# A change to a kernel

A Trainium2 kernel in Tile for eight cores. Each change is traced through the code before it is run; then its result is given, and at the end why.

## The inputs

From the reference program:

~~~python
D_MODEL = 1024
BATCH = 1
SEQ = 1024
DEPTH = 2
GRID_W = 64
CTX_LEN = 256
N_MIXERS = 2
EPS = 1e-6
D_RNN = 1024
RG_BLOCKS = 8
RG_BLOCK = D_RNN // RG_BLOCKS
CONV_W = 4
CONV_LEFT = 2
RG_C = 8.0
DA_HEADS = 8
DA_HEAD_DIM = D_MODEL // DA_HEADS // 2
ROPE_THETA = 10000.0
Q_BLOCK = 128
N_EXPERTS = 32
N_GROUPS = 4
EXPERTS_PER_GROUP = N_EXPERTS // N_GROUPS
TOP_K = 2
D_EXPERT = 512
MOE_BLOCK = 128
kernel_name = 'hybrid_rglru_diffattn_groupmoe_block'
_drawn_inputs = setup_float32
def setup_float32(seed: int = 0) -> dict:
    key = jax.random.key(0)
    ks = iter(jax.random.split(key, 40))
    f32 = jnp.float32
    nrm = lambda shape, sc: jax.random.normal(next(ks), shape, f32) * sc
    n_rg = (DEPTH + N_MIXERS - 1) // N_MIXERS
    n_da = DEPTH // N_MIXERS
    D = D_MODEL
    a8 = jax.random.uniform(next(ks), (n_rg, 2, D_RNN), f32, 0.9, 0.999)
    p = a8 ** (1.0 / RG_C)
    rg_lambda = jnp.log(p) - jnp.log1p(-p)
    return {
        'x': nrm((BATCH, SEQ, D), 1.0),
        'c': nrm((BATCH, D), 1.0),
        'ctx': nrm((BATCH, CTX_LEN, D), 1.0),
        'c_ctx': nrm((D,), 1.0),
        'w_mod': nrm((DEPTH, D, 6 * D), 0.5 * D ** -0.5),
        'b_mod': nrm((DEPTH, 6 * D), 0.02),
        'norm1_g': 1.0 + nrm((DEPTH, D), 0.05),
        'norm2_g': 1.0 + nrm((DEPTH, D), 0.05),
        'rg_w_in': nrm((n_rg, D, 2 * D_RNN), D ** -0.5),
        'rg_conv_w': nrm((n_rg, CONV_W, D_RNN), CONV_W ** -0.5),
        'rg_conv_b': nrm((n_rg, D_RNN), 0.02),
        'rg_gate_a_w': nrm((n_rg, 2, RG_BLOCKS, RG_BLOCK, RG_BLOCK), RG_BLOCK ** -0.5),
        'rg_gate_a_b': nrm((n_rg, 2, D_RNN), 0.02),
        'rg_gate_x_w': nrm((n_rg, 2, RG_BLOCKS, RG_BLOCK, RG_BLOCK), RG_BLOCK ** -0.5),
        'rg_gate_x_b': nrm((n_rg, 2, D_RNN), 0.02),
        'rg_lambda': rg_lambda,
        'rg_w_out': nrm((n_rg, D_RNN, D), D_RNN ** -0.5),
        'da_w_qkv': nrm((n_da, D, 3 * D), D ** -0.5),
        'da_lambda': nrm((n_da, 4, DA_HEAD_DIM), 0.1),
        'da_subln_g': 1.0 + nrm((n_da, 2 * DA_HEAD_DIM), 0.05),
        'da_w_o': nrm((n_da, D, D), D ** -0.5),
        'router_w': nrm((D, N_EXPERTS), D ** -0.5),
        'router_bias': nrm((N_EXPERTS,), 0.01),
        'moe_w_gate': nrm((DEPTH, N_EXPERTS, D, D_EXPERT), D ** -0.5),
        'moe_w_up': nrm((DEPTH, N_EXPERTS, D, D_EXPERT), D ** -0.5),
        'moe_w_down': nrm((DEPTH, N_EXPERTS, D_EXPERT, D), D_EXPERT ** -0.5),
        'final_g': 1.0 + nrm((D,), 0.05),
    }
def setup_float32(seed=0):
    import zlib
    import numpy as np
    out = dict(_drawn_inputs(seed))
    spreads = {}
    factors = {'rg_gate_a_b': 6.961, 'rg_gate_x_b': 4.724, 'da_subln_g': 4.146}
    for name, (base, spread) in spreads.items():
        noise = np.random.default_rng([zlib.crc32(name.encode()), seed]).standard_normal(out[name].shape)
        drawn = base * np.exp(spread * noise) if base else spread * noise
        out[name] = __import__('jax').numpy.asarray(drawn.astype(out[name].dtype))
    for name, factor in factors.items():
        out[name] = (out[name] * factor).astype(out[name].dtype)
    return out
def setup_inputs():
    return {k: jnp.asarray(v).astype(jnp.bfloat16) for k, v in setup_float32(0).items()}
~~~

## The kernel

This version passes the check below. Parts that the changes do not touch are left out, as marked.

~~~python
import math
import numpy as np
import ml_dtypes
import concourse.bass as bass
from concourse import mybir
BF = mybir.dt.bfloat16
F = mybir.dt.float32
HF = mybir.dt.float16
U32 = mybir.dt.uint32
I32 = mybir.dt.int32
A = mybir.ActivationFunctionType
O = mybir.AluOpType
X = mybir.AxisListType.X
RG = [list(range(8))]
R8 = ("core_a", "core_b", "hbm")
EPS = 1e-6
NB = 4
WS = 128 * NB - 1
NBX = 2
WX = 128 * NBX - 1
NW = 1 + -(-(1280 - WS) // WX)
def input_shard_spec():
    return {
        "w_mod": (None, None, R8),
        "b_mod": (None, R8),
        "rg_conv_w": (None, None, R8),
        "rg_conv_b": (None, R8),
        "rg_gate_a_w": (None, None, R8, None, None),
        "rg_gate_x_w": (None, None, R8, None, None),
        "rg_gate_a_b": (None, None, R8),
        "rg_gate_x_b": (None, None, R8),
        "rg_lambda": (None, None, R8),
    }
def rope_np():
    t = np.arange(1024)
    inv = 1.0 / (10000.0 ** (np.arange(16, dtype=np.float32) / 16))
    ang = np.stack([t // 64, t % 64], -1).astype(np.float32)[:, :, None] * inv
    ang = np.broadcast_to(ang[:, :, None, :], (1024, 2, 2, 16)).reshape(1024, 64)
    c, s = np.cos(ang).T, np.sin(ang).T
    cs = np.concatenate([np.concatenate([c, c], 0), np.concatenate([s, s], 0)], 1)
    rot = np.zeros((128, 128), np.float32)
    for d in range(128):
        b, o = d // 32, d % 32
        if o < 16:
            rot[b * 32 + o + 16, d] = -1.0
        else:
            rot[b * 32 + o - 16, d] = 1.0
    return cs, rot
def kernel(tc, ins, outs):
    nc = tc.nc
    pid = nc.partition_id()
    bf = ml_dtypes.bfloat16
    V, S, G, T = nc.vector, nc.scalar, nc.gpsimd, nc.tensor
    ident_np = np.eye(128, dtype=np.float32)
    tri_np = np.triu(np.ones((128, 128), np.float32))
    cs_np, rot_np = rope_np()
    cb = nc.inline_tensor(np.concatenate([ident_np, tri_np, np.ones((128, 128), np.float32), rot_np], 1).astype(bf), name="cbf")
    cf = nc.inline_tensor(ident_np, name="cidf")
    ccs = nc.inline_tensor(cs_np.astype(bf), name="crope")
    p_i = np.arange(128, dtype=np.float32)
    cols = [np.stack([r * 160 + p_i, np.ones(128)], 1) for r in range(8)]
    cols += [np.stack([(g * 4 + p_i // 32) * 160 + 128 + p_i % 32, np.ones(128)], 1) for g in range(2)]
    cols += [np.stack([r * 128 + p_i, np.ones(128)], 1) for r in range(8)]
    sh_np = np.zeros((128, 224), np.float32)
    sh_np[np.arange(32), 96 + np.arange(32)] = 1.0
    ch_np = np.concatenate([np.broadcast_to(np.where(np.arange(512) < WS, np.arange(1, 513), -1).astype(np.float32)[None], (128, 512))] + cols + [sh_np], 1)
    chf = nc.inline_tensor(ch_np.astype(np.float16), name="chf")
    cm_np = np.zeros((128, 128), np.float32)
    cm_np[:, 0:32] = np.arange(32)[None]
    cm_np[:, 86] = EPS
    cm_np[:, 87] = 1.0
    cm_np[:, 99] = -0.5
    cm_np[:, 101:100 + NW] = (WS + np.arange(NW - 1) * WX)[None]
    cm_np[0:32, 88] = 1.0
    cmf = nc.inline_tensor(cm_np, name="cmf")
    oz_np = np.zeros((64, 1280), np.float32)
    oz_np[0] = 1.0
    ozc = nc.inline_tensor(oz_np.astype(bf), name="ozc")
    htab = [nc.dram_tensor("htab0", [1280, 1024], BF), nc.dram_tensor("htab1", [1024, 1024], BF)]
    yt_ = [nc.dram_tensor("ytab%d" % h, [1280, 512], BF) for h in range(2)]
    ytab = [[t_[:] for t_ in yt_], [t_[0:1024, :] for t_ in yt_]]
    def exch(outap, inap, kind, pat):
        with tc.collective(replica_groups=RG, shared_outs=[outap], sems=1) as cc:
            inc = cc.remote_dma_broadcast_einops(outap, inap, remote_sem=cc.sems[0], **{kind: pat})
            cc.wait_inc(cc.sems[0], inc, acquire=[outap])
    def pools(stack, **kw):
        g = tc.tile_pool(**kw)
        p = g.__enter__()
        stack.append(g)
        return p
    st = []
    P = pools(st, name="P", bufs=1)
    cbt = P.tile([128, 512], BF, name="cbt")
    nc.sync.dma_start(out=cbt[:], in_=cb[:])
    identb, trib, onesb, rotb = (cbt[:, i * 128:(i + 1) * 128] for i in range(4))
    identf = P.tile([128, 128], F, name="identf")
    ch = P.tile([128, 772], HF, name="ch")
    dmy = P.tile([128, 2], F, name="dmy")
    cm = P.tile([128, 128], F, name="cm")
    iota512 = ch[:, 0:512]
    shf = ch[:, 548:772]
    iota32 = cm[:, 0:32]
    epst = cm[:, 86:87]
    vecT = P.tile([128, 96], F, name="vecT")
    mod = [P.tile([128, 48, 2], F, name="mod%d" % l) for l in range(2)]
    xo = P.tile([128, 8, 160], F, name="xo")
    rw = P.tile([128, 8, 32], BF, name="rw")
    rbias = P.tile([128, 32], BF, name="rbias")
    W0s, E_s = [], []
    EE_s = []
    EE = pools(EE_s, name="EE", bufs=1)
    Ep = pools(E_s, name="E", bufs=1, side="right")
    EPs = []
    PS = pools(EPs, name="PSE", bufs=2, space=bass.MemoryType.PSUM)
    EN = mybir.EngineType
    rows = Ep.tile([28, 128], BF, name="rows")
    rows2 = Ep.tile([53, 128], BF, name="rows2")
    onesf = Ep.tile([128, 128], F, name="onesf")
    upad = Ep.tile([128, 1286], BF, name="upad")
# ... lines 120 to 122 left out
    lv = Ep.tile([128, 4, 64], BF, name="lv")
    wmod = [EE.tile([128, 8, 768], BF, name="wmod", bufs=2) for _ in range(2)]
    xT = Ep.tile([128, 8, 1280], BF, name="xT", tag="xT")
    ssq = Ep.tile([128, 10], F, name="ssq")
    win = Ep.tile([128, 8, 256], BF, name="win")
    gw = Ep.tile([128, 4, 128], BF, name="gw")
    wout = Ep.tile([128, 8, 1024], BF, name="wout")
    zr = Ep.tile([128, 512], BF, name="zr")
    G.memset(zr[:], 0.0)
    xt_ = {}
    def load_mod(l):
        nc.sync.dma_start(out=wmod[l][:], in_=ins["w_mod"][l].rearrange("(k p) f -> p k f", p=128))
    def load_win(h):
        nc.sync.dma_start(out=win[:, :, h * 128:h * 128 + 128], in_=ins["rg_w_in"][0].rearrange("(k p) f -> p k f", p=128)[:, :, bass.ds(pid * 128 + 1024 * h, 128)])
    def load_x(t):
        xt_[t] = EE.tile([128, 1024], BF, name="xt", bufs=8)
        nc.sync.dma_start(out=xt_[t][:], in_=ins["x"][0, t * 128:(t + 1) * 128, :] if t < 8 else ins["ctx"][0, (t - 8) * 128:(t - 7) * 128, :])
    def proc_x(t, act):
        tp = PS.tile([128, 8, 128], BF, name="tpx", tag="tp")
        for k in range(8):
            T.transpose(tp[:, k, :], xt_[t][:, k * 128:(k + 1) * 128], identb)
        V.tensor_copy(xT[:, :, t * 128:(t + 1) * 128], tp[:])
        sq = EE.tile([128, 1024], BF, name="sq", bufs=2)
        if act:
            S.activation(sq[:], xt_[t][:], A.Square, accum_out=ssq[:, t:t + 1])
        else:
            V.scalar_tensor_tensor(sq[:], xt_[t][:], 1.0, xt_[t][:], op0=O.mult, op1=O.mult, accum_out=ssq[:, t:t + 1])
    CH = [(0, 512), (512, 512), (1024, 256)]
# ... lines 151 to 170 left out
    S.dma_start(out=lv[:], in_=ins["da_lambda"][:].broadcast_to([128, 4, 64]))
    S.dma_start(out=cm[:], in_=cmf[:])
    S.dma_start(out=identf[:], in_=cf[:])
    for t in (8, 9, 0, 1):
# ... lines 175 to 185 left out
    vps = PS.tile([128, 28], BF, name="vps", tag="tp")
# ... lines 187 to 192 left out
    sc_f = Ep.tile([128, 16], F, name="sc_f")
    S.activation(sc_f[:], cv, A.Silu)
    hl = Ep.tile([128, 8, 4], BF, name="hl")
# ... lines 196 to 199 left out
    sp4 = Ep.tile([128, 6], F, name="sp4")
    ls, sgl = vecT[:, 82:86], vecT[:, 86:87]
    vps2 = PS.tile([128, 53], BF, name="vps2", tag="tp")
# ... lines 203 to 205 left out
    lp = Ep.tile([128, 2, 64], F, name="lp")
    V.tensor_tensor(lp[:, 0], lv[:, 0], lv[:, 1], op=O.mult)
    V.tensor_tensor(lp[:, 1], lv[:, 2], lv[:, 3], op=O.mult)
    V.tensor_reduce(ls[:, 0:2], lp[:], axis=X, op=O.add)
    S.activation(sp4[:, 0:2], lamT, A.Exp, scale=-1.0)
    S.activation(ls[:, 0:2], ls[:, 0:2], A.Exp)
    S.activation(sp4[:, 0:2], sp4[:, 0:2], A.Ln, bias=1.0)
    gabh = Ep.tile([128, 4], F, name="gabh")
    V.tensor_scalar(gabh[:, 0:2], gab, 0.5, None, op0=O.mult)
    V.tensor_scalar(gabh[:, 2:4], gxb, 0.5, None, op0=O.mult)
    dg = Ep.tile([128, 4, 128], BF, name="dg")
# ... lines 217 to 219 left out
    def adaln(l):
        mp = PS.tile([128, 12, 2, 2], F, name="mp", tag="mm", bufs=4)
        for q in range(6):
            for k in range(8):
                T.matmul(mp[:, q].rearrange("p a b -> p (a b)"), wmod[l][:, k, q * 128:(q + 1) * 128], hl[:, k, :], start=(k == 0), stop=(k == 7))
        mown = Ep.tile([128, 6, 2], F, name="mown", bufs=2)
        V.tensor_tensor(mown[:], mp[:, 0:6, 0, :], bmodT[:, l * 6:(l + 1) * 6].unsqueeze(2).broadcast_to([128, 6, 2]), op=O.add)
        V.tensor_tensor(mown[:], mown[:], mp[:, 0:6, 1, :], op=O.add)
        exch(mod[l][:].rearrange("p (r q) c -> p r (q c)", r=8), mown[:].rearrange("p q c -> p (q c)"), "repeat", "R p f -> S p R f")
    def mv(l, m, cond):
        return mod[l][:, m * 8:(m + 1) * 8, cond]
    def gsc(pool, l, m, gv, cond, nm):
        t = pool.tile([128, 8], F, name=nm)
        V.scalar_tensor_tensor(t[:], mv(l, m, cond), 1.0, gv[:, l * 8:(l + 1) * 8], op0=O.add, op1=O.mult)
        return t
# ... lines 235 to 256 left out
    wsc = [Ep.tile([128, 8, 256], BF, name="wsc%d" % c, tag="wsc%d" % c) for c in range(2)]
    shl = Ep.tile([128, 8, 4], BF, name="shl")
# ... lines 259 to 270 left out
    rsc = Ep.tile([128, 10], F, name="rsc")
# ... lines 272 to 275 left out
    rstd = Ep.tile([128, 1280], F, name="rstd", tag="rq")
    dgr = EE.tile([128, 10, 128], F, name="dgr")
    bp = PS.tile([128, 2, 4], F, name="bp", tag="bp", bufs=1)
    bia0 = Ep.tile([128, 2, 2], F, name="bia0")
    bia = Ep.tile([128, 2, 2], F, name="bia")
    def shift_bias(yu):
        for k in range(8):
            T.matmul(bp[:, yu, :], win[:, k, yu * 128:(yu + 1) * 128], shl[:, k, :], start=(k == 0), stop=(k == 7))
        V.tensor_copy(bia0[:, yu], bp[:, yu, 0:2])
        V.tensor_tensor(bia[:, yu], bia0[:, yu], bp[:, yu, 2:4], op=O.add)
    def diag_rstd(ci):
        o, n = CH[ci]
        t0, tn = o // 128, n // 128
        V.tensor_tensor(dgr[:, t0:t0 + tn], identf[:].unsqueeze(1).broadcast_to([128, tn, 128]), rsc[:, t0:t0 + tn].unsqueeze(2).broadcast_to([128, tn, 128]), op=O.mult)
    def row_rstd(ci):
        o, n = CH[ci]
        t0, tn = o // 128, n // 128
        rp = PS.tile([128, 512], F, name="rps", tag="tp")
        T.matmul(rp[:, 0:n], onesf[:], dgr[:, t0:t0 + tn].rearrange("p t c -> p (t c)"), start=True, stop=True)
        S.copy(rstd[:, o:o + n], rp[:, 0:n])
    uoff = [2, 514, 1029]
    ysb = Ep.tile([128, 1280], F, name="ysb")
    def proj(yu, ci):
        o, n = CH[ci]
        c = 1 if ci == 2 else 0
        mp = PS.tile([128, 512], F, name="yups", tag="mm", bufs=4)
        for k in range(8):
            T.matmul(mp[:, 0:n], wsc[c][:, k, yu * 128:(yu + 1) * 128], xT[:, k, o:o + n], start=(k == 0), stop=(k == 7))
        return mp
    def unnorm(yu, ci, mp):
        o, n = CH[ci]
        c = 1 if ci == 2 else 0
        V.tensor_tensor(ysb[:, o:o + n], mp[:, 0:n], rstd[:, o:o + n], op=O.mult)
        if yu:
            S.activation(upad[:, uoff[ci]:uoff[ci] + n], ysb[:, o:o + n], A.Identity, bias=bia[:, 1, c:c + 1])
    uc = Ep.tile([128, 1280], BF, name="uc")
    def conv(ci):
        o, n = CH[ci]
        mp = PS.tile([128, 512], F, name="cps", tag="mm", bufs=4)
        for k in range(4):
            a = uoff[ci] - 2 + k
            T.matmul(mp[:, 0:n], dg[:, k, :], upad[:, a:a + n], start=(k == 0), stop=(k == 3))
        S.activation(uc[:, o:o + n], mp[:, 0:n], A.Identity, bias=convb)
# ... lines 319 to 341 left out
    wg0 = W0.tile([128, 4, 8, 512], BF, name="wg0")
    wu0 = W0.tile([128, 4, 8, 512], BF, name="wu0")
    wd0 = W0.tile([128, 4, 4, 1024], BF, name="wd0")
    def load_w(w, j, l, src):
        return nc.sync.dma_start(out=w[:, j], in_=src[l, bass.ds(pid + 8 * j, 1)].rearrange("o (k p) f -> p (o k) f", p=128))
    wl = []
    def chain(i):
        if len(wl) >= 2:
            tc.add_manual_dep(i.ins, wl[-2].ins.name, mybir.DependencyInfo(mybir.DependencyClass.Sync, mybir.DependencyReason.DATA), reason="at most two large loads in flight")
        wl.append(i)
# ... lines 352 to 358 left out
    trs = [None, Ep.tile([128, 1280], F, name="tr1")]
    tis = [Ep.tile([128, 1280], F, name="ti%d" % d) for d in range(2)]
    ats = [None, Ep.tile([128, 1280], F, name="at1")]
    def gate(gi, d, tt):
        for ci in ((2, 0, 1), (2, 1, 0))[d]:
            o, n = CH[ci]
            mp = PS.tile([128, 512], F, name="gps", tag="mm", bufs=4)
            T.matmul(mp[:, 0:n], gw[:, gi * 2 + d, :], uc[:, o:o + n], start=True, stop=True)
            S.activation(tt[:, o:o + n], mp[:, 0:n], A.Tanh, bias=gabh[:, gi * 2 + d:gi * 2 + d + 1], scale=0.5)
    def decay(d):
        S.activation(ats[d][:], trs[d][:], A.Exp, bias=sp4[:, 4 + d:5 + d], scale=sp4[:, 4 + d:5 + d])
        S.activation(trs[d][:], trs[d][:], A.Tanh, bias=sp4[:, 2 + d:3 + d], scale=sp4[:, 2 + d:3 + d])
    def gated(d):
        V.scalar_tensor_tensor(tis[d][:], tis[d][:], 1.0, uc[:], op0=O.add, op1=O.mult)
# ... lines 373 to 376 left out
    big = Ep.tile([128, 4, 1280], F, name="hbig", tag="xT")
# ... lines 378 to 388 left out
    zT = Ep.tile([128, 8, 160], BF, name="zT", tag="wsc0")
    yg = Ep.tile([128, 1280], BF, name="yg", tag="rq")
# ... lines 391 to 408 left out
    for i, (o, n) in enumerate(parts):
        V.tensor_tensor_scan(h0[:, o:o + n], at[:, o:o + n], b[:, o:o + n], prev, O.mult, O.add)
        prev = h0[:, o + n - 1:o + n]
        E_ = V if i == 2 else G
# ... lines 413 to 416 left out
    zo = Ep.tile([128, 8, 160], BF, name="zo", tag="wsc1")
    def warm(psp, tag, bufs, w, r, cnt, wp=None):
        if wp is None:
            wp = psp.tile([128, 512], F, name="warm", tag=tag, bufs=bufs)
        n_ = int(np.prod(r.shape[1:]))
        o_ = wp[:, 0:n_] if len(r.shape) == 2 else wp[:, 0:n_].rearrange("p (a b) -> p a b", b=r.shape[-1])
        for _ in range(cnt):
            T.matmul(o_, w, r, start=True, stop=True)
    warm(PS, "mm", 4, onesb, zT[:, 4:7].rearrange("p s t -> p (s t)"), 9)
    front.__exit__(None, None, None)
    exch(zo[:], zT[:], "rearrange", "R p S f -> S p R f")
    SEG = [(0, 128, 0), (128, 32, 1)]
    wqkv = P.tile([128, 8, 3, 128], BF, name="wqkv")
    rope = P.tile([128, 2, 1024], BF, name="rope")
    def mid0(t):
        for w in (wqkv[0:1, 0, 0, 0:1], rope[0:1, 0, 0:1]):
            G.tensor_copy(w, t)
        for i in range(3):
            nc.sync.dma_start(out=wqkv[:, :, i, :], in_=ins["da_w_qkv"][0].rearrange("(k p) f -> p k f", p=128)[:, :, bass.ds(pid * 128 + 1024 * i, 128)])
        nc.sync.dma_start(out=rope[:], in_=ccs[:].rearrange("p (a t) -> p a t", a=2))
    def residual(op_fn, l, m, segs, pool, psp, tag, bufs, pre, nxt=None):
        n = segs[-1][0] + segs[-1][1]
        rp = psp.tile([128, 160], F, name="rp", tag=tag, bufs=bufs)
# ... lines 440 to 443 left out
        for kk in range(10):
            if kk < 8:
                op = op_fn(kk)
            if kk >= 2:
                T.matmul(rp[:, 0:n], onesb, sqs[kk - 2][:, 0:n], start=(kk == 2), stop=(kk == 9))
            if kk < 8:
                for (o, nn, c) in segs:
                    V.scalar_tensor_tensor(xo[:, kk, o:o + nn], op[:, o:o + nn], mv(l, m, c)[:, kk:kk + 1], xo[:, kk, o:o + nn], op0=O.mult, op1=O.add)
                sqs.append(pool.tile([128, 160], BF, name="rsq", bufs=4))
                S.activation(sqs[kk][:, 0:n], xo[:, kk, 0:n], A.Square)
        order.__exit__(None, None, None)
        rs = P.tile([128, 160], F, name="rs", bufs=1)
        S.activation(rs[:, 0:n], rp[:, 0:n], A.Sqrt, bias=epst, scale=1.0 / 1024)
        ri = P.tile([128, 160], F, name="ri", bufs=1)
# ... lines 458 to 461 left out
    def mm_out(w, z, n, psp, tag, bufs):
        def fn(kk):
            op = psp.tile([128, 160], F, name="ops", tag=tag[kk % len(tag)], bufs=bufs)
            for k in range(8):
                T.matmul(op[:, 0:n], w[:, k, kk * 128:(kk + 1) * 128], z[:, k, 0:n], start=(k == 0), stop=(k == 7))
            return op
        return fn
    def normmod(pool, rs, l, mshift, gv, segs, h):
        n = segs[-1][0] + segs[-1][1]
        t1 = pool.tile([128, 8, 160], F, name="nm_t1", tag="nm_t1")
# ... lines 472 to 486 left out
    def last(comb, pool, psp, pre):
        ft = pool.tile([128, 8, 128], BF, name="ft", tag="sgm0")
        fr = pool.tile([128, 2, 512], BF, name="fr", tag="sgm1")
        fall = pool.tile([128, 2, 8, 512], BF, name="fall", tag="hT")
        fst = pool.tile([128, 2], F, name="fst")
        frs = pool.tile([128, 2], BF, name="frs")
        falls = pool.tile([128, 8, 2], BF, name="falls")
        rst = pool.tile([128, 8], F, name="rst")
        S.activation(dmy[:, 0:1], pre, A.Sqrt, bias=epst, scale=0.0)
        with tc.collective(replica_groups=RG, shared_outs=[fall[:], falls[:]], sems=3) as cc:
            rp = psp.tile([128, 160], F, name="rp", tag="up0")
            incs = [None] * 3
            for kk in range(8):
# ... lines 500 to 503 left out
                sq = pool.tile([128, 128], BF, name="fsq", bufs=2)
                S.activation(sq[:], xo[:, kk, 0:128], A.Square)
                T.matmul(rp[:, 0:1], sq[:], onesb[:, 0:1], start=(kk == 0), stop=(kk == 7))
                if kk % 4 == 0:
                    tp = psp.tile([128, 512], BF, name="ftp", tag="up1")
# ... lines 509 to 531 left out
    def moe(l, rs, wg, wu, wd, side, mid=None):
# ... lines 533 to 539 left out
        M = pools(ms, name="M%d" % l, bufs=1, side=side)
        PM = pools(ms, name="PM%d" % l, bufs=1, space=bass.MemoryType.PSUM)
        gps = [PM.tile([128, 512], F, name="gp%d" % i) for i in range(2)]
        ups = [PM.tile([128, 512], F, name="up%d" % i) for i in range(2)]
        yps = [PM.tile([128, 512], F, name="yq%d" % i) for i in range(2)]
        M2 = pools(m2s, name="MA%d" % l, bufs=1, side=side)
        h2 = M2.tile([128, 8, 160], F, name="h2f")
        h2b = M2.tile([128, 8, 128 * ns], BF, name="h2b")
        h2l = M2.tile([128, 8, 128 * ns], BF, name="h2l")
# ... lines 549 to 556 left out
        rowsb = M2.tile([128, 2, 1024], BF, name="rowsb")
        for si, (o, nn, c) in reversed(list(enumerate(segs))):
            tp = PM.tile([128, 8, 128], BF, name="tpr", tag="ty", bufs=2)
# ... lines 560 to 562 left out
        infa = M.tile([128, 8, 96], BF, name="infa")
        nw = ns + 1
        tab = htab[l][:].rearrange("(r t) f -> r t f", r=8)
        lg = PM.tile([128, 2, 32], F, name="lg", tag="ty", bufs=2)
        sg = M.tile([128, 2, 32], F, name="sg")
        ss = M.tile([128, 2, 32], F, name="ss")
        g8 = M.tile([128, 2, 4, 8], F, name="g8")
        gs4 = M.tile([128, 2, 4], F, name="gs4")
        gm = M.tile([128, 2], F, name="gm")
        m8 = M.tile([128, 2, 8], F, name="m8")
        e8 = M.tile([128, 2, 8], U32, name="e8")
        e8f = M.tile([128, 2, 2], F, name="e8f")
        oh = M.tile([128, 2, 2, 32], F, name="oh")
        msk = M.tile([128, 2, 32], BF, name="msk")
        info = M.tile([128, 3, 32], BF, name="info")
        with tc.collective(replica_groups=RG, shared_outs=[htab[l][:], infa[:]], sems=ns + 2) as cc:
            incs = [None, None]
            def send(si, f0, f1, sem):
                o, nn, c = segs[si]
                return cc.remote_dma_broadcast_einops(tab[:, o:o + nn, f0:f1], rowsb[0:nn, si, f0:f1], remote_sem=sem, repeat="R p f -> S R p f")
# ... lines 583 to 594 left out
            V.tensor_tensor(gs4[:, w_], g8[:, w_, :, 0], g8[:, w_, :, 1], op=O.add)
            V.tensor_reduce(gm[:, w_], gs4[:, w_], axis=X, op=O.max)
            V.tensor_tensor(gs4[:, w_], gs4[:, w_], gm[:, w_].unsqueeze(2).broadcast_to([128, ns, 4]), op=O.is_lt)
            V.scalar_tensor_tensor(ss[:, w_].rearrange("p s (g e) -> p (s g) e", g=4), gs4[:, w_].rearrange("p s g -> p (s g)").unsqueeze(2).broadcast_to([128, 4 * ns, 8]),
                                   -1e30, ss[:, w_].rearrange("p s (g e) -> p (s g) e", g=4), op0=O.mult, op1=O.add)
# ... lines 600 to 607 left out
            if ctx:
                V.scalar_tensor_tensor(msk[:, 1], oh[:, 1, 0], 1.0, oh[:, 1, 1], op0=O.mult, op1=O.add)
                V.tensor_scalar(msk[:, 1], msk[:, 1], cm[:, 88:89], None, op0=O.mult)
            cps = PM.tile([128, 3, 32], F, name="cps", tag="ty", bufs=2)
            T.matmul(cps[:, 0, :], trib, msk[:, 0, :], start=True, stop=True)
            T.matmul(cps[:, ns, :], onesb, msk[:, 0, :], start=True, stop=not ctx)
            if ctx:
                T.matmul(cps[:, ns, :], onesb, msk[:, 1, :], start=False, stop=True)
                T.matmul(cps[:, 1, :], onesb, msk[:, 0, :], start=True, stop=False)
                T.matmul(cps[:, 1, :], trib, msk[:, 1, :], start=False, stop=True)
            V.tensor_tensor(info[:, w_], cps[:, w_], msk[:, w_], op=O.mult)
# ... lines 619 to 629 left out
        w32 = M.tile([128, 2, 32], F, name="w32")
        w8 = M.tile([128, 2, 8], F, name="w8")
        w8b = M.tile([128, 2, 8], BF, name="w8b")
        wsum = M.tile([128, 2], F, name="wsum")
        V.tensor_tensor(w32[:, w_], oh[:, w_, 0], oh[:, w_, 1], op=O.add)
        V.tensor_tensor(w32[:, w_], w32[:, w_], sg[:, w_], op=O.mult)
        for si in range(ns):
            V.tensor_reduce(w8[:, si], w32[:, si].rearrange("p (g c) -> p c g", c=8), axis=X, op=O.add)
        V.tensor_reduce(wsum[:, w_], w8[:, w_], axis=X, op=O.add)
        V.reciprocal(wsum[:, w_], wsum[:, w_])
        V.tensor_tensor(w8b[:, w_], w8[:, w_], wsum[:, w_].unsqueeze(2).broadcast_to([128, ns, 8]), op=O.mult)
        ordered = tc.manual_schedule(engines={mybir.EngineType.DVE, mybir.EngineType.PE})
        ordered.__enter__()
        sel = M.tile([128, 8, nw, 4], F, name="sel")
        V.tensor_copy(sel[:], infa[:, :, 0:32 * nw].rearrange("p r (w j c) -> p r w j c", w=nw, c=8)[:, :, :, :, bass.ds(pid, 1)].rearrange("p r w j o -> p r w (j o)"))
        cnt = M.tile([128, 4, 8], F, name="cnt")
        V.tensor_copy(cnt[:], sel[:, :, ns, :].rearrange("p r j -> p j r"))
        inc = M.tile([128, 4, 8], F, name="inc")
        V.tensor_tensor_scan(inc[:].rearrange("p j r -> p (j r)"), cm[:, 87:88].broadcast_to([128, 32]), cnt[:].rearrange("p j r -> p (j r)"), 0.0, O.mult, O.add)
        exc = M.tile([128, 8, 4], F, name="exc")
        V.tensor_tensor(exc[:], inc[:].rearrange("p j r -> p r j"), cnt[:].rearrange("p j r -> p r j"), op=O.subtract)
        code = sel[:, :, 0:ns, :]
        pos = M.tile([128, nt, 4], F, name="pos")
        V.tensor_tensor(pos[:].rearrange("p (r w) j -> p r w j", w=ns), code, exc[:].unsqueeze(2).broadcast_to([128, 8, ns, 4]), op=O.add)
        pj = M.tile([128, nt, 4], F, name="pj")
        V.scalar_tensor_tensor(pj[:].rearrange("p (r w) j -> p r (w j)", w=ns), code.rearrange("p r w j -> p r (w j)"), 0.5, pos[:].rearrange("p (r w) j -> p r (w j)", w=ns), op0=O.is_gt, op1=O.mult)
        nt2 = 10 if ctx else 8
        def pack(src, nm):
            col = M.tile([128, nt2], F, name=nm)
            sv = src[:].rearrange("p (r w) j -> p r w j", w=ns)
            V.tensor_reduce(col[:, 0:8], sv[:, :, 0, :], axis=X, op=O.add)
            if ctx:
                cx = M.tile([128, 8], HF, name=nm + "c")
                with nc.allow_low_precision("slot numbers up to 1280 are exact in fp16"):
                    V.tensor_reduce(cx[:], sv[:, :, 1, :], axis=X, op=O.add)
                cp = PM.tile([128, 2], F, name=nm + "p", tag="ty", bufs=2)
                for q in range(4):
                    T.matmul(cp[:], shf[:, 96 - 32 * q:224 - 32 * q], cx[:].rearrange("p (g q) -> p q g", q=4)[:, q], start=(q == 0), stop=(q == 3))
                V.tensor_copy(col[:, 8:10], cp[:])
            return col
        slot = pack(pj, "slot")
        tcol = ch[:, 512:532] if ctx else ch[:, 532:548]
        big = M3.tile([128, 16, 1024], BF, name="big", tag="big")
        xgT = big[:, 0:8, :]
        hT = M3.tile([128, 4, 2048], BF, name="hT", tag="hT")
        yT = M3.tile([128, 8, 1024], BF, name="yT")
        sgms = [M3.tile([128, 512], F, name="sgm%d" % i) for i in range(2)]
        for t_ in gps + ups + yps + sgms:
            tc.keep_in_program_order(S.activation(t_[:], iota512, A.Copy, scale=0.0))
        def gather(gcol, b):
            xg = big[:, 8 + b]
            G.indirect_dma_start(out=xg, out_offset=None, in_=htab[l][:], in_offset=bass.IndirectOffsetOnAxis(ap=gcol, axis=0))
            return xg
        PEe, DVe = mybir.EngineType.PE, mybir.EngineType.DVE
        def onehot(col, w, nm):
            ips = PM.tile([128, 4, 2], F, name=nm, tag="ty", bufs=2)
            for t in range(nt2):
                oht = M.tile([128, 512], HF, name="oht", bufs=4)
                V.tensor_scalar(oht[:, 0:128 * w], iota512[:, 0:128 * w], col[:, t:t + 1], None, op0=O.is_equal)
                for j in range(w):
                    T.matmul(ips[:, j, :], oht[:, j * 128:(j + 1) * 128], tcol[:, 2 * t:2 * t + 2], start=(t == 0 and j == 0), stop=(t == nt2 - 1 and j == w - 1))
            isb = M.tile([128, 4, 2], F, name="isb", bufs=2)
            gi = M.tile([128, 4], U32, name="gi" + nm)
            V.tensor_copy(gi[:, 0:w], ips[:, 0:w, 0])
            V.tensor_copy(isb[:, 0:w], ips[:, 0:w])
            return isb, gi
        def scat_rows(isb, w, nm):
            tf = M.tile([128, 4], F, name="tf", bufs=2)
            V.tensor_scalar(tf[:, 0:w], isb[:, 0:w, 1], -8192.0, 8192.0, op0=O.mult, op1=O.add)
            V.tensor_tensor(tf[:, 0:w], tf[:, 0:w], isb[:, 0:w, 0], op=O.add)
            sci = M.tile([128, 4], U32, name="sci" + nm)
            V.tensor_copy(sci[:, 0:w], tf[:, 0:w])
            return sci
        def index(col, w, nm):
            isb, gi = onehot(col, w, nm)
            return gi, scat_rows(isb, w, nm)
        cti = M.tile([128, 16], I32, name="cti")
        def extents(base, nm, ws=WS):
            en = M.tile([128, 5], F, name="en" + nm)
            nn_ = M.tile([128, 4], F, name="nn" + nm)
            zz = M.tile([128, 4], F, name="zz" + nm)
            ci = M.tile([128, 8], I32, name="ci" + nm)
            V.memset(en[:, 0:1], 0.0)
            if base is None:
                V.tensor_scalar(en[:, 1:5], inc[:, :, 7], float(ws), None, op0=O.min)
            else:
                V.tensor_scalar(en[:, 1:5], inc[:, :, 7], base, 0.0, op0=O.subtract, op1=O.max)
                V.tensor_scalar(en[:, 1:5], en[:, 1:5], float(ws), None, op0=O.min)
            V.tensor_tensor(nn_[:], en[:, 1:5], en[:, 0:4], op=O.subtract)
            V.tensor_scalar(zz[:], nn_[:], 0.5, float(ws), op0=O.is_lt, op1=O.mult)
            V.tensor_scalar(ci[:, 0:4], nn_[:], 1.0, None, op0=O.max)
            V.tensor_tensor(ci[:, 4:8], en[:, 0:4], zz[:], op=O.max)
            return ci
        why = "clamped to the window above"
        def offs(ci, ety):
            return nc.values_load_multi_w_load_instructions(ci[0:1, 4:8], engines=(ety,), min_val=0, max_val=512, skip_runtime_bounds_check_because=why)[1]
        def regs(ci, eng, ety):
            nv = nc.values_load_multi_w_load_instructions(ci[0:1, 0:4], engines=(ety,), min_val=1, max_val=512, skip_runtime_bounds_check_because=why)[1]
            sr = [eng.shape_register(j) for j in range(4)]
            eng.move_shape(sr, [[(1, v)] for v in nv])
            return sr
        isb1, gi = onehot(slot, NB, "ips")
        xg = [gather(gi[:, j:j + 1], j) for j in range(NB)]
        ci1 = extents(None, "1")
        tot = M.tile([128, 2], I32, name="tot")
        V.tensor_copy(tot[:, 0:1], inc[:, 3, 7:8])
        wn = M.tile([128, NW], F, name="wn")
        wc = M.tile([128, 1], F, name="wc")
        V.tensor_scalar(wn[:], cm[:, 100:100 + NW], inc[:, 3, 7:8], None, op0=O.is_lt)
        V.tensor_reduce(wc[:], wn[:], axis=X, op=O.add)
        V.tensor_copy(tot[:, 1:2], wc[:])
        sci = scat_rows(isb1, NB, "1")
        V.memset(xgT[:, :, 512:1024], 0.0)
        V.memset(yT[:, :, 0:512], 0.0)
        dw = M.tile([128, 8, 160], BF, name="dw")
        for si, (o, nn, c) in enumerate(segs):
            G.tensor_tensor(dw[0:nn, :, o:o + nn], identb[0:nn, 0:nn].unsqueeze(1).broadcast_to([nn, 8, nn]), w8b[0:nn, si].unsqueeze(2).broadcast_to([nn, 8, nn]), op=O.mult)
        ordered.__exit__(None, None, None)
        def xe(j):
            return big[:, 8 + 4 * ((j - 1) % 2):12 + 4 * ((j - 1) % 2), :].rearrange("p a (b c) -> p (a b) c", c=512) if j else xgT[:, :, 0:512]
        def take(j, dv, gv):
            V.tensor_copy(xe(j)[:, :, 0:256], xgT[:, :, bass.ds(dv[j], 256)])
            G.tensor_copy(xe(j)[:, :, 256:512], xgT[:, :, bass.ds(gv[j] + 256, 256)])
        def gateup(j, sr, ar, then=None):
            for f in range(4):
                gp, up = gps[f % 2], ups[f % 2]
                for w, ps in ((wg, gp), (wu, up)):
                    for k in range(8):
                        T.matmul(ps[:].shape_from_register(sr[j]), w[:, j, k, f * 128:(f + 1) * 128], xe(j)[:, k, :].shape_from_register(sr[j]), start=(k == 0), stop=(k == 7))
                sgm = sgms[f % 2]
                S.activation(sgm[:].shape_from_register(ar[j]), gp[:].shape_from_register(ar[j]), A.Silu)
                V.tensor_tensor(hT[:, f, j * 512:(j + 1) * 512], sgm[:], up[:], op=O.mult)
                if then is not None:
                    then(f)
        def down(j, c, sr, cr, yp, act):
            for f in range(4):
                T.matmul(yp[:].shape_from_register(sr[j]), wd[:, j, f, c * 128:(c + 1) * 128], hT[:, f, j * 512:(j + 1) * 512].shape_from_register(sr[j]), start=(f == 0), stop=(f == 3))
            (S.copy if act else V.tensor_copy)(yT[:, c, bass.ds(cr[act][j], 512)], yp[:])
        def flat(ap):
            return ap.rearrange("p o f -> p (o f)")
        scat = [[], []]
        def rows_out(h, sc, loop=False):
            for b in range(NBX if loop else NB):
                tp = PM.tile([128, 4, 128], BF, name="tpy", tag="ty", bufs=2)
                for c in range(4):
                    T.transpose(tp[:, c, :], yT[:, 4 * h + c, b * 128:(b + 1) * 128], identb)
                yr = M3.tile([128, 512], BF, name="yr", tag="yrx" if loop else "yr", bufs=2 if loop else 4)
                (S.copy if b % 2 else V.tensor_copy)(yr[:], tp[:].rearrange("p a b -> p (a b)"))
                sc_ = G.indirect_dma_start(out=ytab[l][h], out_offset=bass.IndirectOffsetOnAxis(ap=sc[:, b:b + 1], axis=0), in_=yr[:], in_offset=None, oob_is_err=False)
                if not loop:
                    for o_ in scat[h]:
                        tc.declare_no_dep(sc_.ins, o_.ins.name, reason="the blocks' rows are disjoint")
                    scat[h].append(sc_)
        ACe, POe = mybir.EngineType.Activation, mybir.EngineType.Pool
        nov = nc.values_load(tot[0:1, 0:1], min_val=0, max_val=1280, skip_runtime_bounds_check_because="at most every token")
        with tc.If(nov > WS):
            nwin = nc.values_load(tot[0:1, 1:2], min_val=1, max_val=NW, skip_runtime_bounds_check_because="one for the first window and one for each later window that is reached")
            with tc.For_i(1, nwin) as it:
                wsl = M.tile([128, nt2], F, name="wsl")
                V.tensor_scalar(wsl[:], slot[:], cm[:, bass.ds(it + 100, 1)], None, op0=O.subtract)
                V.scalar_tensor_tensor(wsl[:], wsl[:], WX + 0.5, wsl[:], op0=O.is_lt, op1=O.mult)
                g3, s3 = index(wsl, NBX, "ips3")
                ci3 = extents(cm[:, bass.ds(it + 100, 1)], "3", WX)
                for b in range(NBX):
                    xw = gather(g3[:, b:b + 1], 4 + b)
                    tp = PM.tile([128, 8, 128], BF, name="tpg", tag="ty", bufs=2)
                    for k in range(8):
                        T.transpose(tp[:, k, :], xw[:, k * 128:(k + 1) * 128], identb)
                    V.tensor_copy(xgT[:, :, b * 128:(b + 1) * 128], tp[:])
                with tc.For_i(0, 4) as jx:
                    nx = nc.values_load(ci3[0:1, bass.ds(jx, 1)], engines=(PEe,), min_val=1, max_val=512, skip_runtime_bounds_check_because=why)
                    ox = nc.values_load(ci3[0:1, bass.ds(jx + 4, 1)], engines=(DVe,), min_val=0, max_val=512, skip_runtime_bounds_check_because=why)
                    sx = T.shape_register(4)
                    T.move_shape([sx], [[(1, nx)]])
                    V.tensor_copy(xe(1), xgT[:, :, bass.ds(ox, 512)])
                    with tc.For_i(0, 4) as fx:
                        for w, ps in ((wg, gps[0]), (wu, ups[0])):
                            for k in range(8):
                                T.matmul(ps[:].shape_from_register(sx), flat(w[:, bass.ds(jx, 1), k, bass.ds(fx * 128, 128)]), xe(1)[:, k, :].shape_from_register(sx), start=(k == 0), stop=(k == 7))
                        S.activation(sgms[0][:], gps[0][:], A.Silu)
                        V.tensor_tensor(flat(hT[:, bass.ds(fx, 1), 0:512]), sgms[0][:], ups[0][:], op=O.mult)
                    with tc.For_i(0, 8) as cx:
                        for f in range(4):
                            T.matmul(yps[0][:].shape_from_register(sx), flat(wd[:, bass.ds(jx, 1), f, bass.ds(cx * 128, 128)]), hT[:, f, 0:512].shape_from_register(sx), start=(f == 0), stop=(f == 3))
                        V.tensor_copy(flat(yT[:, bass.ds(cx, 1), bass.ds(ox, 512)]), yps[0][:])
                for h in range(2):
                    rows_out(h, s3, True)
        S.activation(dmy[:, 0:1], identf[:, 0:1], A.Silu, scale=0.0)
        flow = tc.manual_schedule(engines={PEe, DVe, ACe, POe})
        flow.__enter__()
        pr = regs(ci1, T, PEe)
        cr = offs(ci1, DVe), offs(ci1, ACe)
        ar = regs(ci1, S, ACe)
        gr = offs(ci1, POe)
        warm(PM, "", 1, onesb, cbt[:], 3, gps[0])
        for b in range(NB):
            tp = PM.tile([128, 8, 128], BF, name="tpg", tag="ty", bufs=2)
            for k in range(8):
                T.transpose(tp[:, k, :], xg[b][:, k * 128:(k + 1) * 128], identb)
            bs = slice(b * 128, (b + 1) * 128)
            V.tensor_copy(xgT[:, 0:4, bs], tp[:, 0:4])
            S.copy(xgT[:, 4:8, bs], tp[:, 4:8])
        for j in (1, 2):
            take(j, cr[0], gr)
        for j in range(4):
            def early(f):
                if j == 2 and f == 0:
                    take(3, cr[0], gr)
                for c in ((0,), (1, 2), (3,), (4, 5))[f] if j else ():
                    down(j - 1, c, pr, cr, yps[c % 2], 1)
            gateup(j, pr, ar, early)
            if j == 0 and mid:
                mid(hT[0:1, 0, 0:1])
        ybk = yps + gps + ups
        nd = [0]
        def downs(j, cs):
            for c in cs:
                down(j, c, pr, cr, ybk[nd[0] % 6], nd[0] % 2)
                nd[0] += 1
        downs(3, range(4))
        downs(0, (6, 7))
        rows_out(0, sci)
        yb = M3.tile([128, 2, 8, 1024], BF, name="yb", tag="big")
        with tc.collective(replica_groups=RG, shared_outs=[yb[:]], sems=2) as cc:
            ri = []
            for h in range(2):
                if h:
                    for j in (1, 2):
                        downs(j, (6, 7))
                    downs(3, range(4, 8))
                    rows_out(1, sci)
                yv = ytab[l][h].rearrange("(s t) f -> s t f", s=8)
                ri.append(sum(cc.remote_dma_broadcast_einops(yb[0:nn, si, :, h * 512:(h + 1) * 512], yv[:, o:o + nn, :], remote_sem=cc.sems[h], rearrange="R S p f -> S p R f")
                              for si, (o, nn, c) in enumerate(segs)))
            flow.__exit__(None, None, None)
            warm(PM, "mm", 1, onesb, hT[:, 3, 1536:2048], 8, gps[0])
            for h in range(2):
                cc.wait_inc(cc.sems[h], ri[h], acquire=[yb[0:nn, si, :, h * 512:(h + 1) * 512] for si, (o, nn, c) in enumerate(segs)])
        def comb(kd):
            tg = ("ty", "yq0", "ty", "yq1")[kd % 4]
            op = PM.tile([128, 160], F, name="cmb", tag=tg, bufs=2 if tg == "ty" else 1)
            for si, (o, nn, c) in enumerate(segs):
                for r in range(8):
                    T.matmul(op[:, o:o + nn], yb[0:nn, si, r, kd * 128:(kd + 1) * 128], dw[0:nn, r, o:o + nn], start=(r == 0), stop=(r == 7))
            return op
        if ctx:
            rs2 = residual(comb, l, 5, segs, M, PM, "up0", 1, hT[:, 3, 2047:2048])
        else:
            rs2 = last(comb, M3, PM, hT[:, 3, 2047:2048])
        for g in reversed(m3s):
            g.__exit__(None, None, None)
        for g in reversed(ms):
            g.__exit__(None, None, None)
        return rs2
    rs = residual(mm_out(wout, zo, 160, PS, ("mm",), 4), 0, 2, SEG, Ep, PS, "rp", 1, zT[:, 7, 0:1], A.Sigmoid)
    for g in reversed(EPs):
        g.__exit__(None, None, None)
    for g in reversed(E_s):
        g.__exit__(None, None, None)
    rs = moe(0, rs, wg0, wu0, wd0, "right", mid0)
    for g in reversed(W0s):
        g.__exit__(None, None, None)
    W1bs = []
    W1b = pools(W1bs, name="W1b", bufs=1, side="right")
    wg1 = W1b.tile([128, 4, 8, 512], BF, name="wg1")
    wu1 = W1b.tile([128, 4, 8, 512], BF, name="wu1")
    wd1 = W1b.tile([128, 4, 4, 1024], BF, name="wd1")
    at_s = []
    Ap = pools(at_s, name="A", bufs=1)
    PA = pools(at_s, name="PA", bufs=1, space=bass.MemoryType.PSUM)
    wo = Ap.tile([128, 8, 1024], BF, name="wo")
    h1 = Ap.tile([128, 8, 160], BF, name="h1")
    hT = Ap.tile([128, 2, 8, 4, 160], BF, name="hTall")
    normmod(Ap, rs, 1, 0, n1g, SEG, h1)
    with tc.collective(replica_groups=RG, shared_outs=[hT[:, 0], hT[:, 1]], sems=2) as cc:
        ri = [cc.remote_dma_broadcast_einops(hT[:, h].rearrange("p r k t -> p r (k t)"), h1[:, 4 * h:4 * h + 4].rearrange("p k t -> p (k t)"), remote_sem=cc.sems[h], repeat="R p f -> S p R f") for h in range(2)]
        for h in range(2):
            cc.wait_inc(cc.sems[h], ri[h], acquire=[hT[:, h]])
    G.tensor_copy(wo[0:1, 0, 0:1], hT[0:1, 1, 0, 0, 0:1])
    nc.sync.dma_start(out=wo[:], in_=ins["da_w_o"][0].rearrange("(k p) f -> p k f", p=128))
    qb = Ap.tile([128, 1024], BF, name="qb")
    kb = Ap.tile([128, 1024], BF, name="kb")
    qA = [Ap.tile([128, 1024], BF, name="qA%d" % i) for i in range(2)]
    kA = [Ap.tile([128, 1280], BF, name="kA%d" % i) for i in range(2)]
    zm = [Ap.tile([128, 128], BF, name="zm%d" % i, bufs=1) for i in range(4)]
    vt = Ap.tile([128, 10, 136], BF, name="vt")
# ... lines 916 to 922 left out
    KQ2 = [PA.tile([128, 2, 512], F, name="qkps", tag="s", bufs=2) for _ in range(2)]
    KQ = [KQ2[q // 2][:, q % 2] for q in range(4)]
    CV = PA.tile([128, 4, 128], F, name="cvps", tag="st", bufs=2)
    VV = [PA.tile([128, 4, 128], F, name="vvps", tag="o", bufs=2) for _ in range(2)]
    def qkv_v(h, v2):
        for t in range(4):
            for k in range(4):
                T.matmul(VV[v2][:, t, :], hT[:, h, v2 * 4 + t, k, 0:128], wqkv[:, 4 * h + k, 2, :], start=(h == 0 and t == 0 and k == 0), stop=(h == 1 and t == 3 and k == 3))
    def qkv_c(h, hc):
        for k in range(4):
            for t in range(2):
                T.matmul(CV[:, t, :], wqkv[:, 4 * h + k, 1, :], hc[:, t, k, :], start=(h == 0 and k == 0 and t == 0), stop=False)
            for t in range(2):
                T.matmul(CV[:, 2 + t, :], hc[:, t, k, :], wqkv[:, 4 * h + k, 2, :], start=False, stop=(h == 1 and k == 3 and t == 1))
    warm(PA, "o", 2, onesb, h1[:, 0:3].rearrange("p k t -> p (k t)"), 11)
    for h in range(2):
        hc = Ap.tile([128, 2, 4, 128], BF, name="hc", bufs=2)
# ... lines 940 to 952 left out
    for q4 in range(4):
        dst, fA, isq, o = (kb, kA, False, q4 * 512) if q4 < 2 else (qb, qA, True, (q4 - 2) * 512)
        mp = KQ[q4]
        rp = PA.tile([128, 512], F, name="rotps", tag="st", bufs=2)
# ... lines 957 to 959 left out
        t1 = Ap.tile([128, 512], F, name="rt1", bufs=2)
        t2 = Ap.tile([128, 512], F, name="rt2", bufs=2)
# ... lines 962 to 972 left out
    ofa = Ap.tile([128, 8, 128], F, name="ofa", tag="nm_t1")
    s2 = Ap.tile([128, 8], F, name="s2")
    oT = Ap.tile([128, 8, 128], BF, name="oT")
    KC = [(0, 512), (512, 512), (1024, 256)]
    sps, mxs, pTs, ops_, rcs, of1s = {}, {}, {}, {}, {}, {}
    NQ = 8
    BL = [(i, b0, bn) for i in range(2) for b0, bn in ((0, 4), (4, 4), (8, 2))]
    def qsl(p):
        return slice(p * 128, (p + 1) * 128)
    def a_s(p, c):
        o, n = KC[c]
        sps[p] = PA.tile([128, 2, 512], F, name="sps", tag="s", bufs=2)
        for i in (1, 0):
            own = slice(64 * i, 64 * i + 64)
            T.matmul(sps[p][:, 1 - i, 0:n], qA[i][own, qsl(p)], kA[i][own, o:o + n], start=True, stop=True)
        if c == 0:
            mxs[p] = Ap.tile([128, 2, 4], F, name="mx", bufs=2)
        V.tensor_reduce(mxs[p][:, :, c], sps[p][:, :, 0:n], axis=X, op=O.max)
        if c == 2:
            V.tensor_reduce(zm[p % 4][:, 0:128:64], mxs[p][:, :, 0:3], axis=X, op=O.max, negate=True)
    def a_r(p):
        T.matmul(sps[p][:, 1, 256:384], zm[p % 4][:], identb, start=True, stop=True)
        for i in range(2):
            r0 = 64 - 64 * i
            S.copy(qA[i][r0:r0 + 1, qsl(p)], sps[p][r0:r0 + 1, 1, 256:384])
    def a_t(p, j):
        i, b0, bn = BL[j]
        if j % 3 == 0:
            pTs[p, i] = Ap.tile([128, 10, 128], BF, name="pT", bufs=3)
        sp = PA.tile([128, 4, 128], F, name="stps", tag="st", bufs=2)
        for kt in range(bn):
            T.matmul(sp[:, kt, :], kA[i][:, (b0 + kt) * 128:(b0 + kt + 1) * 128], qA[i][:, qsl(p)], start=True, stop=True)
        S.activation(pTs[p, i][:, b0:b0 + bn, :], sp[:, 0:bn, :], A.Exp)
    def a_v(p, j):
        i, b0, bn = BL[j]
        if j == 0:
            ops_[p] = PA.tile([128, 2, 256], F, name="op", tag="o", bufs=2)
        for kt in range(b0, b0 + bn):
            T.matmul(ops_[p][:, i, 0:129], pTs[p, i][:, kt, :], vt[:, kt, 0:129], start=(kt == 0), stop=(kt == 9))
    def a_rc(p):
        rcs[p] = Ap.tile([128, 2], F, name="rc", bufs=2)
        V.reciprocal(rcs[p][:], ops_[p][:, :, 128])
        V.tensor_scalar(rcs[p][:, 1:2], rcs[p][:, 1:2], ls[:, 3:4], None, op0=O.mult)
    def a_o1(p):
        of1s[p] = Ap.tile([128, 128], F, name="of1", bufs=2)
        S.activation(of1s[p][:], ops_[p][:, 1, 0:128], A.Copy, scale=rcs[p][:, 1:2])
    def a_of(p):
        V.scalar_tensor_tensor(ofa[:, p, :], ops_[p][:, 0, 0:128], rcs[p][:, 0:1], of1s[p][:], op0=O.mult, op1=O.add)
    def a_sq(p):
        of2 = Ap.tile([128, 128], F, name="of2", bufs=2)
        S.activation(of2[:], ofa[:, p, :], A.Square, accum_out=s2[:, p:p + 1])
        G.tensor_scalar(s2[:, p:p + 1], s2[:, p:p + 1], 128.0 * EPS, None, op0=O.add)
        G.tensor_tensor(s2[:, p:p + 1], s2[:, p:p + 1], cm[:, 99:100], op=O.pow)
        G.tensor_scalar(ob[:, p, :], ofa[:, p, :], s2[:, p:p + 1], None, op0=O.mult)
    ob = Ap.tile([128, 8, 128], BF, name="ob")
# ... lines 1028 to 1030 left out
    def load_next(t):
        w1, src = ((wg1, ins["moe_w_gate"]), (wu1, ins["moe_w_up"]), (wd1, ins["moe_w_down"]))[nl[0] // 4]
        G.tensor_copy(w1[0:1, nl[0] % 4, 0, 0:1], t)
        load_w(w1, nl[0] % 4, 1, src)
        nl[0] += 1
# ... lines 1036 to 1047 left out
    tp = PA.tile([128, 2, 1024], BF, name="otp", tag="s", bufs=2)
# ... lines 1049 to 1053 left out
    oo = Ap.tile([128, 8, 128], BF, name="oo")
    exch(oo[:], oT[:], "rearrange", "R p S f -> S p R f")
    warm(PA, "o", 2, onesb, oT[:, 4:8].rearrange("p k t -> p (k t)"), 8)
    rs = residual(mm_out(wo, oo, 128, PA, ("st", "s"), 2), 1, 2, SEG[:1], Ap, PA, "o", 2, oT[:, 7, 0:1], A.Sigmoid)
    for g in reversed(at_s):
# ... lines 1059 to 1064 left out
~~~

## The check

Each version is built for the chip and then run in the instruction-level simulator with its race detector on. The run must end, and the outputs must be finite and agree with the reference within bounds. A version can fail by a data race, a semaphore race, a deadlock, NaN or inf, wrong values, a read of memory that it has not written, or a refusal by the build. The simulator fills memory that was never written with NaN and refuses most reads of bytes that still belong to an earlier tile. Tile gives a tile its slot at its first write; tiles of one tag take their slots in the order in which the code first writes them, while other ready work may be reordered; a deadlock over slots is found when the kernel is built. The race detector takes semaphore waits and drains, with what follows from them, as order. Queue order serves between TensorE's matmuls and transposes, except in the row-tile case below; on another engine it does not order a compute instruction's write after an earlier compute instruction's read, whatever the distance. It also counts as data races, when nothing orders them, two engines on one PSUM bank and 32-partition quadrant, reads included; two matmuls from different row tiles of one tiling mode into one bank and quadrant; and two Pool instructions in which different Q7 cores both read or both write the same 16 partitions, the cores being counted from each operand's start partition. A wait on an engine's compute instruction covers its earlier compute instructions. Most reads of SBUF or PSUM bytes last written under another tensor's name are refused, padding included.

## Change 1, to the kernel above

~~~diff
--- before.py
+++ after.py
@@ -14,7 +14,7 @@
 RG = [list(range(8))]
 R8 = ("core_a", "core_b", "hbm")
 EPS = 1e-6
-NB = 4
+NB = 2
 WS = 128 * NB - 1
 NBX = 2
 WX = 128 * NBX - 1
~~~

### Trace

1. The single hunk sets `NB` from 4 to 2.
 - `WS` goes from 511 to 255. `WX` stays 255.
 - `NW` becomes 1 + ceil(1025/255) = 6; it was 1 + ceil(769/255) = 5.
 - Touched: the `iota512` constant, `cm` columns 101:106, `onehot(slot, NB, "ips")`, the gathers into `big[:, 8 + b]`, `extents(None, "1")`, `nov > WS`, the transposes into `xgT`, `scat_rows`, and `rows_out`.

2. Constants. Do the tables still fit?
 - `cm_np[:, 101:100 + NW]` is 101:106, five values: 255, 510, 765, 1020, 1275. The array on the right has NW-1 = 5 elements, and `cm` has 128 columns.
 - `iota512` holds 1..255 at positions 0..254 and -1 from 255 on, still 512 wide, so `ch` keeps 772 columns.
 - `wn` is [128, 6] and reads `cm[:, 100:106]`, with column 100 zero. Shapes agree.

3. First-window index. `onehot` with w = 2 writes `ips[:, 0:2]`, and `gi[:, 0:2]`, `isb[:, 0:2]` are the only parts read. `scat_rows` with w = 2 writes `sci[:, 0:2]`, and `rows_out` reads `sc[:, b:b + 1]` for b = 0, 1. No unwritten column is read here.

4. Overflow windows. Can the -1 now at position 255 match?
 - The window loop uses w = NBX = 2, so position 255 is compared. `wsl` keeps negative differences, since `is_lt` is true for them.
 - At it = 1 the base is 255, so the token with slot 254 gives -1 and is scattered from row 255.
 - That token lies in the first window, whose `rows_out` comes later in the code and rewrites its row.
 - At it = 2 the base is 510 and slot 509 gives -1. No later window rewrites that row, so a core with more than 510 tokens would keep a wrong row.
 - The mean load is 2*1280/8 = 320 in layer 0, so this is possible only on a skewed core. It stays a secondary suspicion.

5. Writers of `xgT`. `big` is a fresh `M3.tile([128, 16, 1024], ...)`, and `xgT = big[:, 0:8, :]`.
 - `V.memset(xgT[:, :, 512:1024], 0.0)` covers columns 512..1023.
 - `for b in range(NB)` with `bs = slice(b * 128, (b + 1) * 128)` writes columns 0..127 at b = 0 and 128..255 at b = 1, then stops. With NB = 4 it reached 511 and met the memset.
 - The overflow loop writes `xgT[:, :, b * 128:(b + 1) * 128]` for b = 0, 1 only: 0..255 again.
 - The gathers write `big[:, 8]` and `big[:, 9]` (10 to 13 where used), and `xe(1)`, `xe(2)`, `xe(3)` lie in `big[:, 8:16]`. None lands in rows 0..7.
 - So columns 256..511 of the eight `xgT` rows have no writer in this tile.

6. Does anything read those columns? Expert 0 uses `xgT[:, :, 0:512]` cut by `sr[0]`, at most 255 columns, so it stays inside 0..254.
 - `take` reads `xgT[:, :, bass.ds(dv[j], 256)]` on VectorE and `xgT[:, :, bass.ds(gv[j] + 256, 256)]` on GpSimd, full 256 columns whatever the count.
 - Offsets come from `ci[:, 4:8]`, the larger of `en` and `zz`, both clamped to ws = 255. So gv lies in 0..255.
 - At gv = 0 the Pool read is 256..511, all unwritten. At gv = 80 it is 336..591, and 336..511 is unwritten. At gv = 255 it is 511..766, and column 511 is unwritten.
 - Every possible offset therefore touches an unwritten column, for j = 1 and 2 and again for `take(3, ...)`.

7. Could the overflow branch meet it sooner? For a core with more than 255 tokens, `V.tensor_copy(xe(1), xgT[:, :, bass.ds(ox, 512)])` runs with ox from 0 to 255, reading at least 255..510. It includes columns 256..510, unwritten, and it comes before the main `take`. With a mean of 320 tokens in layer 0, some core must enter this branch.

8. What do those bytes hold? `big` takes about 32 KiB per partition in a pool opened after the front pools closed. The M3 opening line is left out, so its exact address is not printed. Either the bytes last belonged to an earlier tile, whose read is refused, or they are NaN fill. The matmuls cut by `sr` would not consume the excess columns, so a quiet NaN outcome is less likely than a refusal at the copy itself.

9. `yT` by contrast is safe: `V.memset(yT[:, :, 0:512], 0.0)` covers it, and `rows_out` reads 0..255.

10. Weighing: the stale read of `xgT` columns 256..511 is certain on every core and schedule and is met in layer 0, ahead of the possible wrong row of step 4. The forecast is a refused read of memory this tile never wrote.

Verdict before the run: it reads memory that it has not written, or goes out of bounds (chance of passing: 3 in 100).

### Result

The version read memory that it had not written, or went out of bounds.

~~~text
concourse.bass_interp.WorkerFailure: Worker process crashed during simulation: 1 (exit code 1), 2 (exit code 1), 3 (exit code 1), 4 (exit code 1), 5 (exit code 1), 6 (exit code 1), 7 (exit code 1), 8 (exit code 1)
Worker 1 raised RuntimeError: Attempt to read data for sbuf tensor big_1060 (id: 124) accessed memory that's potentially conflicting with
- upad_128 (line 119, id: 20)
- hbig_663 (line 377, id: 77)
(The other workers' errors are in this exception's `raised`, and on stderr.)
~~~

## Trying a fix

Steps 5 to 8 found it: big_1060 (id 124) is the `big` whose unwritten columns 256..511 still hold bytes of upad_128 (line 119, id 20) and hbig_663 (line 377, id 77). Step 4's sentinel and the overflow branch's `xe(1)`, which overwrites pending gathers in `big[:, 8:10]`, need mending too.

~~~diff
--- before.py
+++ after.py
@@ -64,5 +64,5 @@
     sh_np = np.zeros((128, 224), np.float32)
     sh_np[np.arange(32), 96 + np.arange(32)] = 1.0
-    ch_np = np.concatenate([np.broadcast_to(np.where(np.arange(512) < WS, np.arange(1, 513), -1).astype(np.float32)[None], (128, 512))] + cols + [sh_np], 1)
+    ch_np = np.concatenate([np.broadcast_to(np.where(np.arange(512) < WS, np.arange(1, 513), 2048).astype(np.float32)[None], (128, 512))] + cols + [sh_np], 1)
     chf = nc.inline_tensor(ch_np.astype(np.float16), name="chf")
     cm_np = np.zeros((128, 128), np.float32)
@@ -740,5 +740,5 @@
         V.tensor_copy(tot[:, 1:2], wc[:])
         sci = scat_rows(isb1, NB, "1")
-        V.memset(xgT[:, :, 512:1024], 0.0)
+        V.memset(xgT[:, :, 128 * NB:1024], 0.0)
         V.memset(yT[:, :, 0:512], 0.0)
         dw = M.tile([128, 8, 160], BF, name="dw")
@@ -802,9 +802,9 @@
                     sx = T.shape_register(4)
                     T.move_shape([sx], [[(1, nx)]])
-                    V.tensor_copy(xe(1), xgT[:, :, bass.ds(ox, 512)])
+                    V.tensor_copy(xe(2), xgT[:, :, bass.ds(ox, 512)])
                     with tc.For_i(0, 4) as fx:
                         for w, ps in ((wg, gps[0]), (wu, ups[0])):
                             for k in range(8):
-                                T.matmul(ps[:].shape_from_register(sx), flat(w[:, bass.ds(jx, 1), k, bass.ds(fx * 128, 128)]), xe(1)[:, k, :].shape_from_register(sx), start=(k == 0), stop=(k == 7))
+                                T.matmul(ps[:].shape_from_register(sx), flat(w[:, bass.ds(jx, 1), k, bass.ds(fx * 128, 128)]), xe(2)[:, k, :].shape_from_register(sx), start=(k == 0), stop=(k == 7))
                         S.activation(sgms[0][:], gps[0][:], A.Silu)
                         V.tensor_tensor(flat(hT[:, bass.ds(fx, 1), 0:512]), sgms[0][:], ups[0][:], op=O.mult)
~~~

The memset now meets the last transposed column, so reads at offsets 0..255 find written bytes. `xe(2)` is `big[:, 12:16]`; it overwrites only window rows already transposed and spares the first gathers. The value 2048 is exact in fp16 and equals no slot or difference. No space or tile is added. The main risk is the overflow branch, now entered on ordinary loads, which may hide another fault. Chance of passing: 80 in 100.

The patched version passed the check.

The pass confirms that the wider memset closes the refused read; the patched version was not run on a chip. The patch cures the fault and keeps `NB = 2`. No run tested the value 2048 or `xe(2)` alone, so neither is proven by a run. At `NB = 4` the patched memset would again start at 512, so the overflow copy's gap would return; a start at `128 * NBX` would close it there too.

## Why change 1 failed

The deciding rule is the check's: most reads of bytes that still belong to an earlier tile are refused. With `NB = 4` the main transposes filled columns 256 to 511 before `take`. The overflow copy comes before those transposes, so there a branch evidently not taken was the only protection.

The overflow branch holds a second fault by the code, which no run showed. The first gathers are issued before `tc.If(nov > WS)` and transposed after it. `V.tensor_copy(xe(1), xgT[:, :, bass.ds(ox, 512)])` writes `big` rows 8 to 11 in between, so `xg[0]` and `xg[1]` would hold other data. A buffer still to be read must not be reused as scratch.

By the code only the checker objects to the unwritten columns: matmuls stop at the counts in `sr` and `sx`, so they use columns up to 255, all written. The lost gather rows would give wrong values anywhere. Chip: not run.

The trace in hindsight. Steps 5 and 6 decided it: no writer of 256 to 511, and a Pool read that touches them at every offset.

Step 5 is false in "10 to 13 where used": with `NB = 2` the first gathers fill `big` rows 8 and 9, and `gather(g3[:, b:b + 1], 4 + b)` fills 12 and 13; rows 10 and 11 get no gather.

Step 7 reached the overflow copy and asked only what it reads. Its target, `big` rows 8 to 11, still holds the first gathers.

Step 8's doubt, with the M3 opening line left out, is settled: stale bytes, refused. Step 4's wrong row beyond 510 tokens was shown by no run. The patched version removes it by the code, since 2048 matches no difference.

To carry over. When a block-count constant shrinks, list the columns its loop still writes, and compare them with literal memset bounds and with fixed-width reads at register offsets. Do the same inside rarely taken branches that the new count makes common, and check there what each scratch write destroys.
